# A change to a kernel

A Trainium2 kernel in Tile. Each change is traced through the code before it is run; then its result is given, and at the end why.

## The inputs

From the reference program:

~~~python
D_MODEL = 1024
BATCH = 1
SEQ = 512
DEPTH = 2
DEC_BATCH = 8
DEC_SEQ = 4
PAST_LEN = 4096
PAGE_SIZE = 128
N_META = 16
S5_WIDTH = 768
S5_GROUP = 16
S5_GROUPS = S5_WIDTH // S5_GROUP
S5_STATE = 64
LRU_WIDTH = 768
LRU_BLOCK = 64
LRU_BLOCKS = LRU_WIDTH // LRU_BLOCK
LRU_CONV = 4
LRU_C = 8.0
RET_HEADS = 8
RET_DK = 64
RET_DV = 128
RET_QK = RET_HEADS * RET_DK
RET_V = RET_HEADS * RET_DV
RET_CHUNK = 128
ROPE_BASE = 10000.0
N_BRANCH = 3
D_FF = 2816
FFN_CONV = 3
EPS = 1e-6
IN_SPLITS = (S5_WIDTH, LRU_WIDTH, LRU_WIDTH, RET_QK, RET_QK, RET_V, RET_V, N_BRANCH * D_MODEL)
D_IN = S5_WIDTH + 2 * LRU_WIDTH + 2 * RET_QK + 2 * RET_V + N_BRANCH * D_MODEL
kernel_name = 'hybrid_s5_rglru_retention_step'
F32 = jnp.float32
~~~

The reference program's inputs, by name, type and shape:

~~~text
x_prompt: float32 [1, 512, 1024]
x_sample: float32 [8, 4, 1024]
state_s5_re: float32 [2, 8, 48, 64]
state_s5_im: float32 [2, 8, 48, 64]
state_lru: float32 [2, 8, 768]
cache_lru_conv: float32 [2, 8, 3, 768]
state_ret: float32 [2, 8, 8, 64, 128]
cache_ffn_conv: float32 [2, 8, 2, 2816]
meta_tokens: float32 [16, 1024]
g_pre_mix: float32 [2, 1024]
g_post_mix: float32 [2, 1024]
g_pre_ffn: float32 [2, 1024]
g_post_ffn: float32 [2, 1024]
w_in: float32 [2, 1024, 8448]
s5_a_re: float32 [2, 48, 64]
s5_a_im: float32 [2, 48, 64]
s5_log_step: float32 [2, 48]
s5_b_re: float32 [2, 48, 64, 16]
s5_b_im: float32 [2, 48, 64, 16]
s5_c_re: float32 [2, 48, 16, 64]
s5_c_im: float32 [2, 48, 16, 64]
s5_d: float32 [2, 768]
s5_w_glu: float32 [2, 768, 768]
s5_b_glu: float32 [2, 768]
lru_conv_w: float32 [2, 4, 768]
lru_conv_b: float32 [2, 768]
lru_w_a: float32 [2, 12, 64, 64]
lru_b_a: float32 [2, 768]
lru_w_x: float32 [2, 12, 64, 64]
lru_b_x: float32 [2, 768]
lru_lam: float32 [2, 768]
ret_norm_g: float32 [2, 1024]
w_branch_a: float32 [2, 768, 1024]
w_branch_b: float32 [2, 768, 1024]
w_branch_c: float32 [2, 1024, 1024]
w_out: float32 [2, 1024, 1024]
ffn_w_up: float32 [2, 1024, 5632]
ffn_conv_w: float32 [2, 3, 2816]
ffn_conv_b: float32 [2, 2816]
ffn_w_down: float32 [2, 2816, 1024]
~~~

## The kernel

This version passes the check below. Parts that the changes do not touch are left out, as marked.

~~~python
import math
from contextlib import ExitStack
import numpy as np
import concourse.bass as bass
import concourse.tile as tile
from concourse import mybir
from concourse._compat import with_exitstack
FT = mybir.dt.float32
FR = mybir.dt.float32r
AF = mybir.ActivationFunctionType
OP = mybir.AluOpType
PSUM = bass.MemoryType.PSUM
DRAM = bass.MemoryType.DRAM
DEPTH = 2
D = 1024
NT = 560
NP = 528
H = 280
DFF = 2816
NF = 22
EPS = 1e-6
C = 112
MAGIC = 12582912.0
FGRP = (7, 7, 8)
LPH = (1, 1, 2, 2)
NTC = 6
SWAP = 3
ANGLES = (1, 2, 3, 4, 8, 16, 32, 64, 128, 256, 512)
_VEC = [("g_pre_mix", 8), ("g_post_mix", 8), ("g_pre_ffn", 8), ("g_post_ffn", 8), ("s5_d", 24), ("b_glu", 6),
# ... lines 30 to 35 left out
NVEC = _n
_CST = [("ident", 128), ("cos", NT), ("sin", NT), ("causal", C), ("smask", C), ("rowf", 16), ("kdec", 16), ("kds", 64), ("g1", 16), ("g2", 16),
# ... lines 38 to 42 left out
NCST = _n
def _order():
# ... lines 45 to 48 left out
        for _ in range(LPH[hp]):
# ... lines 50 to 59 left out
    o += [("wo", m) for m in range(8)]
    j0 = 0
    for gi, gn in enumerate(FGRP):
        for j in range(j0, j0 + gn):
            o += [("uf", j), ("gf", j)] if j == SWAP else [("gf", j), ("uf", j)]
        o += [("dn", gi * 8 + m) for m in range(8)]
        j0 += gn
    return o
ORDER = _order()
SIX = ("glu", "ba", "bb")
WA_IDX = {c: i for i, c in enumerate(c for c in ORDER if c[0] not in SIX + ("dn",))}
# ... lines 71 to 73 left out
def tile_hybrid_decoder(ctx: ExitStack, tc: tile.TileContext, I, O, cfg=None):
    nc = tc.nc
    cfg = cfg or {}
    depth = cfg.get("depth", DEPTH)
    clk = dict(V=0.0, A=0.0, G=0.0, P=0.0, D=0.0, set=None, used=0.0)
    SETS = {AF.Tanh: (1, 2), AF.Exp: (3, 1), AF.Gelu_apprx_tanh: (2,), AF.Ln: (3,), AF.Sqrt: (4,)}
    class Paced:
        def __init__(self, engine, key):
            self.engine, self.key = engine, key
        def __getattr__(self, name):
            f, key = getattr(self.engine, name), self.key
            def call(out, *a, **k):
                if name == "preload_act_table_set":
                    if clk["set"] != 3:
                        clk["set"] = 3
                        clk["A"] = max(clk["A"], clk["P"]) + 1.3
                        f(out)
                    return
                n = 1
                for d in out.shape[1:]:
                    n *= d
                if key == "P":
                    src = k["rhs"] if name == "matmul" else out
                    clk["P"] += n * (0.42e-3 if src.dtype == FR else 1.7e-3) + 0.005
                elif key == "D":
                    clk["used"] = max(clk["used"], max(clk["P"], clk["V"], clk["A"]) + 2.5)
                else:
                    if key == "A":
                        c = 0.1 + n * 0.83e-3
                        if name == "activation":
                            t = SETS.get(a[1], ())
                            if t and clk["set"] not in t:
                                c += 1.3
                                clk["set"] = t[0]
                    elif key == "V":
                        c = 0.07 + n * (6.4e-3 if name == "reciprocal" else 1.04e-3)
                    else:
                        c = 0.1 + n * (165e-3 if k.get("op") == OP.pow else 1e-3)
                    clk[key] = max(clk[key], clk["P"]) + c
                    clk["used"] = max(clk["used"], clk[key])
                return f(out, *a, **k)
            return call
    V, A, G, P, SP = (Paced(e, k) for e, k in ((nc.vector, "V"), (nc.scalar, "A"), (nc.gpsimd, "G"), (nc.tensor, "P"), (nc.sync, "D")))
    NHL, NRAW = cfg.get("NHL", 4), cfg.get("NRAW", 2)
    NG, NQ, NX = cfg.get("NG", 45), cfg.get("NQ", 10), cfg.get("NX", 3)
    cpool = ctx.enter_context(tc.tile_pool(name="cpool", bufs=1))
    ring = ctx.enter_context(tc.tile_pool(name="ring", bufs=1))
    gen = ctx.enter_context(tc.tile_pool(name="gen", bufs=1))
    dram = ctx.enter_context(tc.tile_pool(name="dram", bufs=1, space=DRAM))
    pm = ctx.enter_context(tc.tile_pool(name="pm", bufs=1, space=PSUM))
    ctx.enter_context(tc.manual_schedule())
    cnt = [0]
    def nm(name):
        cnt[0] += 1
        return f"{name}_{cnt[0]}"
    used = dict(n=8, side=False)
    def slot(name, dt=FT):
        room(1)
        used["n"] += 1
        return gen.tile([128, NT], dt, name=nm(name), tag="s", bufs=NG)
    def drop(n=1):
        used["n"] -= n
    def pad_tile(name):
        return gen.tile([128, 592], FT, name=nm(name), tag="pad", bufs=3)
    def main_ps():
        return pm.tile([128, 512], FT, name=nm("pm"), tag="m", bufs=4)
    def side_ps(tag="x"):
        return pm.tile([128, 512], FT, name=nm("px"), tag=tag, bufs=2)
    def tt(o, a, b, op=OP.mult, e=V):
        e.tensor_tensor(o, a, b, op=op)
    def ts(o, a, s1, op0, s2=None, op1=None):
        if op1 is None:
            V.tensor_scalar(o, a, s1, None, op0=op0)
        else:
            V.tensor_scalar(o, a, s1, s2, op0=op0, op1=op1)
    def stt(o, a, s, b, op0, op1):
        V.scalar_tensor_tensor(o, a, s, b, op0=op0, op1=op1)
    x0 = []
    for k in range(8):
        x0.append(gen.tile([128, NT], FT, name=f"x{k}", tag="s", bufs=NG))
    vec = [cpool.tile([128, NVEC], FT, name=f"vec{l}") for l in range(depth)]
    SP.dma_start(vec[0], I["vec"][0])
    cst = cpool.tile([128, NCST], FT, name="cst")
    def cc(name):
        o, w = CO[name]
        return cst[:, o:o + w]
    def vv(l, name):
        o, w = VO[name]
        return vec[l][:, o:o + w]
# ... lines 163 to 172 left out
    onesm = cpool.tile([128, 128], FT, name="onesm")
    V.memset(onesm, 1.0 / D)
    epsc = cpool.tile([128, 1], FT, name="epsc")
    V.memset(epsc, EPS)
    etile = cpool.tile([128, 24], FT, name="etile")
    V.memset(etile, math.e)
    mhalf = cpool.tile([128, 10], FT, name="mhalf")
# ... lines 180 to 192 left out
    live, liveX = set(), set()
    st = {"raw": 0, "hi": 0, "next": 0, "pool": None, "ahead": 1}
    def issue_raw(upto):
        while st["raw"] <= min(upto, len(chunks) - 1):
            i = st["raw"]
            src = chunks[i][1]
            t = ring.tile([128, 1024], FT, name=f"wr{i}", tag="raw", bufs=NRAW)
            SP.dma_start(t[:, :src.shape[-1]], src)
            raws[i] = t
            st["raw"] += 1
    def late():
        while lates:
            lates.pop(0)()
    def free_pairs():
        return NHL - len(live) + (NX - len(liveX) if st["pool"] is not None else 0)
    def issue_hi():
        i = st["hi"]
        late()
        issue_raw(i)
        n = chunks[i][1].shape[-1]
        if st["pool"] is not None and len(liveX) < NX:
            liveX.add(i)
            pool, b, x = st["pool"], NX, "x"
        else:
            live.add(i)
            pool, b, x = ring, NHL, ""
        hi = pool.tile([128, 1024], FR, name=f"wh{i}", tag="hi" + x, bufs=b)
        lo = pool.tile([128, 1024], FR, name=f"wl{i}", tag="lo" + x, bufs=b)
        r = raws.pop(i)
        A.copy(hi[:, :n], r[:, :n])
        def lo_part():
            V.tensor_tensor(lo[:, :n], r[:, :n], hi[:, :n].bitcast(FT), op=OP.subtract)
            issue_raw(i + NRAW)
        lates.append(lo_part)
        convs[i] = (hi, lo)
        st["hi"] += 1
    def prefetch():
        while free_pairs() > 0 and st["hi"] < min(len(chunks), st["next"] + st["ahead"]):
            issue_hi()
    def weights(tag):
        i = st["next"]
        assert chunks[i][0][0] == tag, (chunks[i][0], tag)
        st["next"] += 1
        prefetch()
        assert i in convs, (i, live)
        if st["hi"] == i + 1:
            late()
        return i, convs[i]
    def release(i):
        live.discard(i)
        liveX.discard(i)
        convs.pop(i)
    side = []
    SLACK, DEEP, SHALLOW = cfg.get("slack", 0.6), cfg.get("deep", 6.0), cfg.get("shallow", 6.0)
    def start(g, low=False):
        s = [g, clk["P"], low, 0]
        side.append(s)
        return s
    def step(s):
        clk["used"] = clk["P"]
        used["side"] = True
        if cfg.get("verbose") == 2:
            print("step", s[0].__name__, "chunk", st["next"], "P %.1f V %.1f A %.1f ready %.1f" % (clk["P"], clk["V"], clk["A"], s[1]), "used", used["n"])
        try:
            s[3] = next(s[0]) or 0
        except StopIteration:
            side.remove(s)
            return
        finally:
            used["side"] = False
        s[1] = clk["used"] + SLACK
    def pump():
        for s in sorted(side, key=lambda s: s[2]):
            if (s in side and s[1] <= clk["P"] and used["n"] + s[3] <= NG
                    and max(clk["V"], clk["A"]) - clk["P"] < (SHALLOW if s[2] else DEEP)):
                step(s)
    def force(but=None):
        for s in sorted(side, key=lambda s: (s[2], s[1])):
            if s is not but and used["n"] + s[3] <= NG:
                step(s)
                return
        assert False, ("no room", used["n"])
    def room(n):
        while used["n"] + n > NG:
            assert not used["side"]
            force()
    def finish(s, what=""):
        if cfg.get("verbose"):
            print("finish", what, s in side, "chunk", st["next"], "t", clk["P"], clk["V"], clk["A"], used["n"], flush=True)
        while s in side:
            clk["P"] = max(clk["P"], s[1])
            if used["n"] + s[3] > NG:
                force(s)
            else:
                step(s)
    pend = []
    def flush(keep=0):
        while len(pend) > keep:
            pend.pop(0)()
    def split(src, hi, lo, sl, scale=None):
        if scale is None:
            A.copy(hi[:, sl], src[:, sl])
            V.tensor_tensor(lo[:, sl], src[:, sl], hi[:, sl].bitcast(FT), op=OP.subtract)
        else:
            A.activation(hi[:, sl], src[:, sl], AF.Copy, scale=scale)
            V.scalar_tensor_tensor(lo[:, sl], src[:, sl], scale, hi[:, sl].bitcast(FT), op0=OP.mult, op1=OP.subtract)
    HS = [slice(0, H), slice(H, NT)]
    ALL = slice(0, NT)
    def wd(h):
        return HS[h].stop - HS[h].start
    def both():
        return slice(HS[0].start, NT)
    def half(w, rhs, h, evac):
        whi, wlo = w
        n = len(rhs)
        ps = main_ps()[:, :wd(h)]
        for k, (xh, xl) in enumerate(rhs):
            ws = slice(k * 128, k * 128 + 128)
            P.matmul(ps, lhsT=whi[:, ws], rhs=xh[:, HS[h]], start=k == 0, stop=False)
            P.matmul(ps, lhsT=whi[:, ws], rhs=xl[:, HS[h]], start=False, stop=False)
            P.matmul(ps, lhsT=wlo[:, ws], rhs=xh[:, HS[h]], start=False, stop=k == n - 1)
            if k == (n - 1) // 2 and n > 2:
                flush()
                pump()
# ... lines 317 to 320 left out
    def unit(tag, rhs, evac, done=None):
        i, w = weights(tag)
        for h in range(2):
            half(w, rhs, h, evac)
        release(i)
        if done is not None:
            pend.append(done)
    def halves_apart(units, between):
        held = []
# ... lines 330 to 335 left out
        for i, w, rhs, evac, done in held:
            half(w, rhs(), 1, evac)
            release(i)
            prefetch()
            if done is not None:
                pend.append(done)
    def in_turn(units):
        for tag, rhs, evac, done in units:
            unit(tag, rhs(), evac, done)
    def log_exp():
        A.preload_act_table_set("natural_log_exp_and_others")
    def rstd(acc, h, r, by=None):
        s, n = HS[h], wd(h)
        r = r[:, s]
        ps = side_ps()[:, :n]
        P.matmul(ps, lhsT=onesm, rhs=acc[:, s], start=True, stop=True)
        yield 1
        t = slot("rt")[:, :n]
        if by is not None:
            tt(ps, ps, by[:, s])
            tt(ps, ps, by[:, s])
# ... lines 357 to 361 left out
        stt(r, t, -3.0, r, OP.add, OP.mult)
        if by is not None:
            tt(r, r, by[:, s])
        drop()
    def sq_of(src, h, ps=None):
        q = slot("sq")
        A.activation(q[:, :wd(h)], src[:, HS[h]] if ps is None else ps, AF.Square)
        return q
    def acc_sq(acc, q, h, first):
        s = HS[h]
        if first:
            V.tensor_copy(acc[:, s], q[:, :wd(h)])
        else:
            tt(acc[:, s], acc[:, s], q[:, :wd(h)], OP.add)
        drop()
    def scaled_split(x, k, hs, g, h):
        s = HS[h]
        if hs[k] is None:
            hs[k] = (slot("hh", FR), slot("hl", FR))
        A.activation(hs[k][0][:, s], x[:, s], AF.Copy, scale=g[:, k:k + 1])
        stt(hs[k][1][:, s], x[:, s], g[:, k:k + 1], hs[k][0][:, s].bitcast(FT), OP.mult, OP.subtract)
    def chain(N, h, src, f, g, sums, by, dst):
        s, n = HS[h], wd(h)
        yield 5
# ... lines 386 to 419 left out
    def until(N, what, h):
        while N[what] < h:
            c = next(c for c in N["gens"] if c in side)
            clk["P"] = max(clk["P"], c[1])
            if used["n"] + c[3] > NG:
                force(c)
            else:
                step(c)
    def norm_of(hs, g):
        return dict(hs=hs, g=g, sums=slot("sums"), r=slot("rn"), split=-1, ready=-1, gens=[])
    def by_column(N, h, out, ps, cols=None):
        until(N, "ready", h)
        tt(out, ps, N["r"][:, HS[h]] if cols is None else cols(N["r"][:, HS[h]]))
    def s5_prep(l, p):
        def t24(name, n=24):
            return cpool.tile([128, n], FT, name=f"{name}{l}", tag=name)
# ... lines 436 to 516 left out
        tt(t1, nr, li)
        tt(ci, ci, t1, OP.subtract)
        tt(ci, ci, den)
        yield 0
# ... lines 521 to 524 left out
        tt(v3(t2), v3(bim), b3(ci))
        tt(bbr, bbr, t2[:, :384], OP.subtract)
        yield 0
        tt(v3(bbi), v3(bim), b3(cr))
# ... lines 529 to 532 left out
        def table(name, n, bases):
# ... lines 534 to 539 left out
            for j in bases:
                m = min(w, n - w)
                br, bi = (x[:, j * 24:j * 24 + 24, None].to_broadcast([128, 24, m]) for x in (cs, sn))
                u3 = u[:, :24 * m].rearrange("p (a m) -> p a m", m=m)
                tt(r3[:, :, w:w + m], r3[:, :, 0:m], br)
                tt(u3, i3[:, :, 0:m], bi)
                tt(r3[:, :, w:w + m], r3[:, :, w:w + m], u3, OP.subtract)
                tt(i3[:, :, w:w + m], i3[:, :, 0:m], br)
                tt(u3, r3[:, :, 0:m], bi)
# ... lines 549 to 551 left out
            p[name] = (r3, i3)
        yield from table("tB", 16, (3, 4, 5, 6))
        yield from table("tA", 9, (7, 8, 9, 10))
        hn, t8 = t24("hn", 384), t2
        w3 = lambda a, j: a[:, j * 192:j * 192 + 192].rearrange("p (a s) -> p a s", s=8)
        a4r, a4i = (x[:, 72:96, None].to_broadcast([128, 24, 8]) for x in (ar, ai))
        tt(w3(hn, 0), w3(h0, 0), a4r)
        tt(w3(t8, 0), w3(h0, 1), a4i)
        tt(hn[:, 0:192], hn[:, 0:192], t8[:, 0:192], OP.subtract)
        tt(w3(hn, 1), w3(h0, 0), a4i)
        tt(w3(t8, 0), w3(h0, 1), a4r)
# ... lines 563 to 568 left out
    def s5_gen(l, sp, p, ud, zd, qt):
        X = {}
        Bk = [sp.tile([128, 256], FT, name=nm("Bk")) for j in range(2)]
        CA = [[sp.tile([128, 320], FT, name=nm("CA")) for j in range(2)] for i in range(2)]
        Dt = [sp.tile([128, 256], FT, name=nm("Dt")) for i in range(2)]
        for t in Bk + CA[0] + CA[1] + Dt:
            G.memset(t, 0.0)
        def build_T(n):
            a0 = 2 * n
            Ar, Ai = (t[:, a0:a0 + 2, :, None].to_broadcast([128, 2, 9, 16]) for t in p["tA"])
            Br, Bi = (t[:, a0:a0 + 2, None, :].to_broadcast([128, 2, 9, 16]) for t in p["tB"])
            Tc, Ts, u = qt("Tc"), qt("Ts"), qt("Tu")
            f = lambda t: t.rearrange("p (a x y) -> p a x y", a=2, x=9)
            tt(f(Tc), Ar, Br)
            tt(f(u), Ai, Bi)
            tt(Tc, Tc, u, OP.subtract)
            u = qt("Tu")
            tt(f(Ts), Ar, Bi)
            tt(f(u), Ai, Br)
            tt(Ts, Ts, u, OP.add)
            X[n] = dict(T=(Tc, Ts))
        def cmul_bd(dst, j0, nj, src, coef, conj):
            (sr, si), (pr, pi) = src, coef
            w = nj * 32
            t = [qt("cm") for _ in range(4)]
            f = lambda a: a[:, :w].rearrange("p (a j i) -> p a j i", a=2, i=16)
            S = lambda a: a[:, :, None, :].to_broadcast([128, 2, nj, 16])
            K = lambda a: a[:, :, :, None].to_broadcast([128, 2, nj, 16])
            tt(f(t[0]), S(sr), K(pr))
            tt(f(t[1]), S(si), K(pi))
            tt(f(t[2]), S(sr), K(pi))
            tt(f(t[3]), S(si), K(pr))
            for g in range(2):
                s = slice(64 * g, 64 * g + 64)
                d = lambda a: a.rearrange("p (a j g i) -> p a j g i", a=2, g=2, i=16)[s, :, j0:j0 + nj, g, :]
                if conj:
                    tt(d(dst[0]), f(t[0])[s], f(t[1])[s], OP.add)
                    tt(d(dst[1]), f(t[3])[s], f(t[2])[s], OP.subtract)
                else:
                    tt(d(dst[0]), f(t[0])[s], f(t[1])[s], OP.subtract)
                    tt(d(dst[1]), f(t[2])[s], f(t[3])[s], OP.add)
        def pair16(t, n):
            return t[:, 32 * n:32 * n + 32].rearrange("p (a i) -> p a i", i=16)
        def put_bd(dst, j0, src):
            for j in range(2):
                for g in range(2):
                    s = slice(64 * g, 64 * g + 64)
                    A.copy(dst[j].rearrange("p (a j g i) -> p a j g i", a=2, g=2, i=16)[s, :, j0, g, :], src[j][s])
        def build_B(n):
            a0 = 2 * n
            bb = [pair16(t, n) for t in p["bb"]]
            put_bd(Bk, 3, bb)
            br = [qt("br") for _ in range(2)]
            for j in range(2):
                f = lambda t: t[:, :256].rearrange("p (a k x) -> p a k x", a=2, k=4)
                A.copy(f(br[j]), f(Bk[j])[:, :, 3, None, :].to_broadcast([128, 2, 4, 32]))
            X[n]["br"] = br
            rev = [x.rearrange("p (j a) -> p a j", a=24)[:, a0:a0 + 2, 2::-1] for x in (p["ar"], p["ai"])]
            cmul_bd(Bk, 0, 3, bb, rev, False)
        def build_C(n):
            a0 = 2 * n
            c2 = [pair16(t, n) for t in p["c"]]
            put_bd(CA[n % 2], 0, c2)
            co = [x.rearrange("p (j a) -> p a j", a=24)[:, a0:a0 + 2, :] for x in (p["ar"], p["ai"])]
            cmul_bd(CA[n % 2], 1, 4, c2, co, True)
        def pe_W(n):
            ca = CA[n % 2]
            pt, pk = side_ps("z"), side_ps("z")
            for j in range(2):
                for a in range(2):
                    o = (j * 2 + a) * 128
                    P.transpose(pt[:, o:o + 128], Bk[j][:, a * 128:a * 128 + 128], ident)
            for a in range(2):
                for j in range(2):
                    P.matmul(pk[:, a * 128:a * 128 + 128], lhsT=X[n]["br"][j][:, a * 128:a * 128 + 128],
                             rhs=ca[j][:, a * 160:a * 160 + 128], start=j == 0, stop=j == 1)
            X[n]["pW"] = (pt, pk)
        def evac_W(n):
            pt, pk = X[n].pop("pW")
            W1 = [qt("W1") for _ in range(2)]
            A.copy(W1[0][:, :256], pt[:, 0:256])
            A.copy(W1[1][:, :256], pt[:, 256:512])
            d = Dt[n % 2].rearrange("p (a x) -> p a x", a=2)
            k3 = pk[:, :256].rearrange("p (a x) -> p a x", a=2)
            for k in range(4):
                s = slice(32 * k, 32 * k + 32)
                A.copy(d[s, :, 32 * k:128], k3[s, :, 0:128 - 32 * k])
            X[n]["W1"] = W1
        def load_V(m):
            v3 = slot("V").rearrange("p (a c) -> p a c", c=140)
            for k in range(4):
                SP.dma_start(v3[32 * k:32 * k + 32], ud[m].rearrange("(a q) k c -> k q a c", q=32)[k])
            X["V", m] = v3
        def V2(n, a):
            return X["V", n // 2][:, (n % 2) * 2 + a, :]
        k3 = lambda t: t[:, :282].rearrange("p (a c) -> p a c", a=2)
        g3 = lambda t: t[:, :264].rearrange("p (a c) -> p a c", a=2)
        f3 = lambda t: t[:, :280].rearrange("p (a c) -> p a c", a=2)
        def pe_Y(n):
            py = side_ps("z")
            hr, hi = X[n]["H"]
            ca, d = CA[n % 2], Dt[n % 2]
            for a in range(2):
                o = py[:, a * 140:a * 140 + 140]
                P.matmul(o, lhsT=ca[0][:, a * 160 + 32:a * 160 + 160], rhs=k3(hr)[:, a, 0:140], start=True, stop=False)
                P.matmul(o, lhsT=ca[1][:, a * 160 + 32:a * 160 + 160], rhs=k3(hi)[:, a, 0:140], start=False, stop=False)
                P.matmul(o, lhsT=d[:, a * 128:a * 128 + 128], rhs=V2(n, a), start=False, stop=True)
            X[n]["py"] = py
        def evac_Y(n):
            py = X[n]["py"]
            z = qt("z")
            for a in range(2):
                stt(z[:, a * 140:a * 140 + 140], V2(n, a), vv(l, "s5_d")[:, 2 * n + a:2 * n + a + 1],
                    py[:, a * 140:a * 140 + 140], OP.mult, OP.add)
            A.activation(z[:, :280], z[:, :280], AF.Gelu_apprx_tanh)
            X[n]["z"] = z
        def put_z(n):
            SP.dma_start(zd[n // 2][:, (n % 2) * 2:(n % 2) * 2 + 2, :], f3(X[n]["z"]))
            X.pop(n)
            if n % 2:
                X.pop(("V", n // 2))
                drop()
        yield 1
        load_V(0)
        build_T(0)
        yield 0
        build_B(0)
        yield 0
        build_C(0)
        yield 0
        pe_W(0)
        yield 0
        evac_W(0)
        t0 = clk["P"]
        for n in range(12):
            while clk["P"] < t0 + n * cfg.get("pace", 0):
                yield 0
            yield 0
            m, x = n // 2, X[n]
            a0 = 2 * n
            psr, psi = side_ps("z"), side_ps("z")
            for ps, w in ((psr, x["W1"][0]), (psi, x["W1"][1])):
                for a in range(2):
                    P.matmul(ps[:, a * 140:a * 140 + 140], lhsT=w[:, a * 128:a * 128 + 128], rhs=V2(n, a), start=True, stop=True)
            x.pop("W1")
            yield 0
            Tc, Ts = (t.rearrange("p (a c) -> p a c", a=2)[:, :, 0:132] for t in x["T"])
            Sr, Si = f3(psr)[:, :, 8:140], f3(psi)[:, :, 8:140]
            t1, t2, t3, t4 = (qt("r") for _ in range(4))
            tt(g3(t1), Sr, Tc)
            tt(g3(t4), Sr, Ts)
            tt(g3(t2), Si, Ts)
            tt(g3(t3), Si, Tc)
            hn = p["hn"]
            for j, ps in enumerate((psr, psi)):
                o = hn[:, j * 192 + a0 * 8:j * 192 + a0 * 8 + 16].rearrange("p (a s) -> p a s", s=8)
                tt(o, o, f3(ps)[:, :, 0:8], OP.add)
            yield 0
            tt(t1[:, :264], t1[:, :264], t2[:, :264], OP.add)
            tt(t3[:, :264], t3[:, :264], t4[:, :264], OP.subtract)
            yield 0
            zr, zi = t2, t4
            for a in range(2):
                e4 = p["E"][:, 72 + a0 + a:73 + a0 + a].to_broadcast([128, 132])
                for z, q in ((zr, t1), (zi, t3)):
                    V.tensor_tensor_scan(z[:, a * 132:a * 132 + 132], e4, q[:, a * 132:a * 132 + 132], 0.0, op0=OP.mult, op1=OP.add)
            hr, hi = qt("Hr"), qt("Hi")
            x["H"] = (hr, hi)
            for j, t in enumerate((hr, hi)):
                G.memset(k3(t)[:, :, 8:9], 0.0)
                A.copy(k3(t)[:, :, 0:8], p["h0"][:, j * 192 + a0 * 8:j * 192 + a0 * 8 + 16].rearrange("p (a s) -> p a s", s=8))
            if n:
                pe_Y(n - 1)
            yield 1
            if n % 2 == 0 and m + 1 < 6:
                load_V(m + 1)
            tt(g3(t1), g3(zr), Tc)
            tt(g3(t3), g3(zi), Ts)
            tt(k3(hr)[:, :, 9:141], g3(t1), g3(t3), OP.subtract)
            yield 0
            tt(g3(t1), g3(zr), Ts)
            tt(g3(t3), g3(zi), Tc)
            tt(k3(hi)[:, :, 9:141], g3(t1), g3(t3), OP.add)
            for j, t in enumerate((hr, hi)):
                A.copy(p["fin"][:, j * 24 + a0:j * 24 + a0 + 2], k3(t)[:, :, 140])
            if n:
                yield 0
                evac_Y(n - 1)
                yield 0
                put_z(n - 1)
            if n + 1 < 12:
                yield 0
                build_T(n + 1)
                yield 0
                build_B(n + 1)
                yield 0
                build_C(n + 1)
                yield 0
                pe_W(n + 1)
                yield 0
                evac_W(n + 1)
        yield 0
        pe_Y(11)
        yield 0
        evac_Y(11)
        yield 0
        put_z(11)
        SP.dma_start(O["s5p"][l], p["fin"])
        SP.dma_start(O["s5s"][l], p["hn"])
    def lru_prep(l, q):
        def t6(name, n=6):
            return cpool.tile([128, n], FT, name=f"{name}{l}", tag=name)
# ... lines 781 to 784 left out
        e, s, z, r, m = t6("le"), t6("lls"), t6("lz"), t6("lrr"), t6("lm")
        stt(e, lam, -1.0, lam, OP.mult, OP.max)
        ts(e, e, -1.0, OP.mult)
        G.tensor_tensor(e, etile[:, :6], e, op=OP.pow)
# ... lines 789 to 798 left out
        stt(r, r, 1.0, s, OP.add, OP.mult)
        ts(m, lam, -1.0, OP.mult, 0.0, OP.max)
        stt(r, r, 2.0, m, OP.mult, OP.add)
        sp2, ha, hx = t6("sp2"), t6("ha"), t6("hx")
# ... lines 803 to 809 left out
    def lru_gen(l, q, j, xp, X, before):
        raw = ring.tile([128, 256], FT, name=nm("lwr"), tag="lwr", bufs=1)
# ... lines 812 to 826 left out
        yield 2
        while before is not None and not before["gated"]:
            yield 2
        hi = ring.tile([128, 256], FR, name=nm("lwh"), tag="lwh", bufs=1)
        lo = ring.tile([128, 256], FR, name=nm("lwl"), tag="lwl", bufs=1)
        A.copy(hi, raw)
        xh, xl = slot("xch", FR), slot("xcl", FR)
        V.tensor_copy(xh, xc)
        tt(xl, xc, xh.bitcast(FT), OP.subtract)
        tt(lo, raw, hi.bitcast(FT), OP.subtract)
        yield 2
        tr, ti = slot("ltr"), slot("lti")
        for t, wo, b in ((tr, 0, q["ha"]), (ti, 128, q["hx"])):
            pss = [main_ps()[:, :H] for _ in range(2)]
            for h, ps in enumerate(pss):
                s = slice(h * H, h * H + H)
                P.matmul(ps, lhsT=hi[:, wo:wo + 128], rhs=xh[:, s], start=True, stop=False)
                P.matmul(ps, lhsT=hi[:, wo:wo + 128], rhs=xl[:, s], start=False, stop=False)
                P.matmul(ps, lhsT=lo[:, wo:wo + 128], rhs=xh[:, s], start=False, stop=True)
            def evac(t=t, b=b, pss=pss):
                for h, ps in enumerate(pss):
                    A.activation(t[:, h * H:h * H + H], ps, AF.Tanh, bias=b[:, j:j + 1], scale=0.5)
                X["evac"] = X.get("evac", 0) + 1
            pend.append(evac)
            n = X.get("evac", 0)
            yield 0
            while X.get("evac", 0) == n:
                yield 0
        X["gated"] = True
        drop(2)
        sp2, sm2 = q["sp2"][:, j:j + 1], q["sm4"][:, j:j + 1]
# ... lines 858 to 894 left out
    def ret_gen(l, hp, T, ycd, rp, before):
        kf, qf = T["k"], T["q"]
        hs = slice(2 * hp, 2 * hp + 2)
        def swapped(t):
            s = slot("rs")
            for a, b in ((0, 32), (32, 0), (64, 96), (96, 64)):
                SP.dma_start(s[a:a + 32], t[b:b + 32])
            return s
        def vs(c, h):
            return T["v"][c // 2][:C, (c % 2) * 256 + h * 128:(c % 2) * 256 + h * 128 + 128]
# ... lines 905 to 916 left out
        while before is not None and before in side:
# ... lines 918 to 969 left out
        S = rp["S"]
# ... lines 971 to 981 left out
        of = []
        def outs(c, po):
            M = C if c < 4 else 80
# ... lines 985 to 996 left out
        def stats(c0, n, po):
            of.append(slot("of"))
            A.copy(of[-1][:C, :n * 256], po[:C, :n * 256])
            for i in range(2 * n):
                V.bn_stats(bn[:C, (c0 * 2 + i) * 6:(c0 * 2 + i) * 6 + 6], po[:C, i * 128:i * 128 + 128])
# ... lines 1002 to 1072 left out
    xmid = dram.tile([128, 8, NT], FT, name="xmid")
    xnext = dram.tile([128, 8, NT], FT, name="xnext")
    def strided_evac(dst4, ps, h, op=A.copy):
        if h == 0:
            op(dst4[:, :, 8:78], ps, lambda a: a.rearrange("p (c k) -> p k c", k=4))
        else:
            op(dst4[:, :, 78:140], ps, lambda a: a[:, :248].rearrange("p (c k) -> p k c", k=4))
            op(dst4[:, :, 0:8], ps, lambda a: a[:, 248:280].rearrange("p (c k) -> p k c", k=4))
    def pad_evac(t, ps, h, hist, N):
        w = hist + 4
        s = HS[h]
        if h == 0:
            by_column(N, h, t[:, hist + s.start:hist + s.stop], ps)
        else:
            n = NP - s.start
            by_column(N, h, t[:, hist + s.start:hist + NP], ps[:, :n], lambda a: a[:, :n])
            v = lambda a: a[:, n:].rearrange("p (s t) -> p s t", t=4)
            by_column(N, h, t[:, hist + NP:hist + NP + 8 * w].rearrange("p (s t) -> p s t", t=w)[:, :, hist:], v(ps), v)
# ... lines 1091 to 1094 left out
            def ev(h, ps, box=box):
                if "t" not in box:
                    box["t"] = slot("u").rearrange("p (k c) -> p k c", k=4)
                strided_evac(box["t"], ps, h, lambda o, ps, f: by_column(N, h, o, f(ps), f))
            def done(box=box, m=m):
                def put():
                    yield 0
                    SP.dma_start(ud[m], box.pop("t"))
                    drop()
                puts.append(start(put()))
            us.append(("u", lambda: N["hs"], ev, done))
        return us
    def k_or_q(T, n, hs):
        def ev(h, ps):
            if n not in T:
                T[n] = slot(n + "f")
            A.copy(T[n][:, HS[h]], ps)
        return (n, lambda: hs, ev, None)
# ... lines 1113 to 1115 left out
        def then():
            until(N, "split", 1)
            between()
            st["pool"] = None
            st["ahead"] = NHL + NX
# ... lines 1121 to 1131 left out
    udd = [[dram.tile([128, 4, 140], FT, name=f"ud{l}_{m}") for m in range(6)] for l in range(depth)]
    TT = [dict() for _ in range(depth)]
    preps = []
    def start_preps(l, low):
        preps[:] = [start(s5_prep(l, pp[l]), low), start(lru_prep(l, qq[l]), low)]
# ... lines 1137 to 1150 left out
    with ExitStack() as ph:
        st["pool"] = ph.enter_context(tc.tile_pool(name="boot", bufs=1))
        N = norm_of([None] * 8, vv(0, "g_pre_mix"))
# ... lines 1154 to 1164 left out
        def u0_between():
            drop(8)
            SP.dma_start(cst, I["cst"])
            for l in range(1, depth):
                SP.dma_start(vec[l], I["vec"][l])
                ts(vec[l][:, 0:32], vec[l][:, 0:32], -0.5, OP.mult)
            start_preps(0, False)
        first_units(N, udd[0], TT[0], u0_between)
        x0 = None
    for l in range(depth):
# ... lines 1175 to 1177 left out
        with ExitStack() as ph:
            sp = ph.enter_context(tc.tile_pool(name=f"s5p{l}", bufs=1))
            def hslot(name):
                return sp.tile([128, 288], FT, name=nm(name), tag="q", bufs=NQ)
            zd = [dram.tile([128, 4, 140], FT, name=f"zd{l}_{m}") for m in range(6)]
            yd = [dram.tile([128, NT], FT, name=f"yd{l}_{m}") for m in range(6)]
            ycd = [dram.tile([128, NT], FT, name=f"ycd{l}_{m}") for m in range(8)]
            def s5_all():
                while preps[0] in side or any(u in side for u in puts):
                    yield 0
                yield from s5_gen(l, sp, p, udd[l], zd, hslot)
            s5 = start(s5_all(), True)
            rp = dict(qd=sp.tile([128, 64], FT, name=f"qd{l}"), qm=[sp.tile([128, 448], FT, name=f"qm{l}{h}") for h in range(2)],
                      kd4=sp.tile([128, 128], FT, name=f"kd4{l}"), k4=sp.tile([128, 128], FT, name=f"k4{l}"),
                      fin=sp.tile([128, 128], FT, name=f"fin{l}"),
                      S=[sp.tile([128, 256], FT, name=f"S{l}{c}") for c in range(4)],
                      bn=sp.tile([128, 60], FT, name=f"bn{l}"), mv=sp.tile([128, 20], FT, name=f"mv{l}"),
                      rn=sp.tile([128, 10], FT, name=f"rn{l}"), nb=sp.tile([128, 10], FT, name=f"nb{l}"))
# ... lines 1196 to 1203 left out
            rtok = sp.tile([128, 5], FT, name=f"rtok{l}")
# ... lines 1205 to 1207 left out
            def lru_units(j):
# ... lines 1209 to 1214 left out
                X = dict(yd=yd[j], gated=False)
                bef = lx[-1][0] if lx else None
                def go():
                    X["gen"] = start(lru_gen(l, q, j, xp, X, bef))
                unit("xb", hs, lambda h, ps: pad_evac(xp, ps, h, 3, N), go)
                def ev(h, ps):
                    if h == 0:
                        X["g"] = slot("gb")
                    by_column(N, h, ps, ps)
                    A.activation(X["g"][:, HS[h]], ps, AF.Gelu_apprx_tanh)
# ... lines 1225 to 1227 left out
            for hp in range(4):
                T = TT[l] if hp == 0 else {}
# ... lines 1230 to 1249 left out
                            def ev(ps=ps, c0=c0, c1=c, T=T):
                                T["v"].append(slot("v"))
                                for i in range(c1 - c0 + 1):
                                    A.activation(T["v"][-1][:C, i * 256:i * 256 + 256], ps[:C, i * 256:i * 256 + 256], AF.Copy,
                                                 scale=rtok[:C, c0 + i:c0 + i + 1])
# ... lines 1255 to 1262 left out
                    def ev(h, ps, box=box):
                        if h == 0:
                            box["t"] = slot("sg")
                        t = box["t"][:, HS[h]]
                        by_column(N, h, ps, ps)
                        A.activation(t, ps, AF.Tanh, scale=0.5)
                        stt(t, t, 1.0, ps, OP.add, OP.mult)
# ... lines 1270 to 1275 left out
                def ev(h, ps):
                    if "t" not in box:
                        box["t"] = new("tg")
                    t = box["t"]
                    by_column(N, h, ps, ps)
                    if n == "ta":
                        strided_evac(t.rearrange("p (k c) -> p k c", k=4), ps, h,
                                     lambda o, ps, f: A.activation(o, f(ps), AF.Tanh, scale=0.5))
                    else:
                        A.activation(t[:, HS[h]], ps, AF.Tanh, scale=0.5)
                unit(n, hs, ev)
                return box
            def load_split(srcs, out, scale=None):
                for src in srcs:
                    yield 3
                    t = slot("y")
                    SP.dma_start(t, src)
                    yield 2
                    a, b = slot("yh", FR), slot("yl", FR)
                    split(t, a, b, ALL, scale)
                    drop()
                    out.append((a, b))
# ... lines 1298 to 1305 left out
                def ev(h, ps, m=m):
                    t = mt[m] = box[m]["t"]
                    stt(t[:, HS[h]], t[:, HS[h]], 1.0, ps, OP.add, OP.mult)
# ... lines 1309 to 1322 left out
                def ev(h, ps, m=m, box=box):
                    stt(ps, box["t"][:, HS[h]], 1.0, ps, OP.add, OP.mult)
                    tt(mt[m][:, HS[h]], mt[m][:, HS[h]], ps, OP.add)
# ... lines 1326 to 1331 left out
        with ExitStack() as ph:
            glp = ph.enter_context(tc.tile_pool(name=f"glu{l}", bufs=1))
            def gslot(name, dt=FT):
                return glp.tile([128, NT], dt, name=nm(name), tag="g", bufs=13)
# ... lines 1336 to 1342 left out
            def split_z():
                for t in zt:
                    yield 2
                    a, b = slot("zh", FR), slot("zl", FR)
                    split(t, a, b, ALL)
                    zh.append((a, b))
# ... lines 1349 to 1352 left out
                def ev(h, ps, m=m):
                    A.activation(ps, ps, AF.Tanh, bias=p["hg"][:, m:m + 1], scale=0.5)
                    stt(zt[m][:, HS[h]], ps, 1.0, zt[m][:, HS[h]], OP.add, OP.mult)
# ... lines 1356 to 1366 left out
            def split_m(i):
                a, b = slot("mh", FR), slot("ml", FR)
                split(mt[i], a, b, ALL, 0.5)
                drop()
                mh[i] = (a, b)
            for m in range(8):
                def ev(h, ps, m=m):
                    stt(ps, ta[m]["t"][:, HS[h]], 1.0, ps, OP.add, OP.mult)
                    for lo, hi, c0, c1 in ((0, NP, 8, 140), (NP, NT, 0, 8)):
                        uv = mt[m][:, lo:hi].rearrange("p (c k) -> p k c", k=4)[:, 2 * h:2 * h + 2, :]
                        tt(uv, uv, ps.rearrange("p (k c) -> p k c", k=2)[:, :, c0:c1], OP.add)
                def done(m=m):
                    if m < 2:
                        drop()
                    split_m(m)
# ... lines 1382 to 1390 left out
        with ExitStack() as ph:
            st["pool"] = fp = ph.enter_context(tc.tile_pool(name=f"ffn{l}", bufs=1))
# ... lines 1393 to 1402 left out
            def out_unit(m):
                def ev(h, ps):
                    if ft[m] is None:
                        ft[m] = slot("fo")
                    A.copy(ft[m][:, HS[h]], ps)
                    acc_sq(acc, sq_of(None, h, ps), h, m == 0)
                return ("wo", lambda: mh, ev, None)
# ... lines 1410 to 1413 left out
            def put_mid(t, k, h):
                SP.dma_start(xmid[:, k, HS[h]], t[:, HS[h]])
            def put_next(t, k, h):
                SP.dma_start(xnext[:, k, HS[h]], t[:, HS[h]])
            def put_y(t, k, h):
                a, b = max(HS[h].start, 16), HS[h].stop
                SP.dma_start(O["y"][:, k * (NT - 16) + a - 16:k * (NT - 16) + b - 16], t[:, a:b])
            N = M = norm_of(mh, vv(l, "g_pre_ffn"))
            def mid(h):
                N["gens"].append(start(chain(M, h, xsrc, ft, gpo, acc, None, put_mid)))
# ... lines 1424 to 1428 left out
            ch = fp.tile([128, 44 * 8], FT, name=f"fch{l}")
            SP.dma_start(ch, I["ffnc"][l])
            oc = fp.tile([128, 22 * 18], FT, name=f"foc{l}")
# ... lines 1432 to 1449 left out
            def up_units(j, apart):
                B = {}
                def ev_g(h, ps):
                    if h == 0:
                        gp = B["gp"] = pad_tile("gp")
                        V.memset(gp[:, c0:c0 + 2], 0.0)
                        A.copy(gp[:, 530:578].rearrange("p (s t) -> p s t", t=6)[:, :, 0:2],
                               ch[:, j * 16:j * 16 + 16].rearrange("p (s t) -> p s t", t=2))
                    pad_evac(B["gp"], ps, h, 2, M)
                def put(src, sl):
                    tt(B["t"][:, sl], B["t"][:, sl], src)
                    split(B["t"], *fh[j], sl)
                def both_in():
                    fh[j] = (slot("fh", FR), slot("fl", FR))
                    put(B["u"][:, both()], both())
                    drop(2)
                def done_g():
                    t = slot("ga")
                    conv_act(j, B.pop("gp"), t)
                    B["t"] = t
                    if B.get("full"):
                        both_in()
                def ev_u(h, ps):
                    if apart:
                        if h == 0:
                            B["u"] = slot("uf")
                        A.copy(B["u"][:, HS[h]], ps)
                        return
                    if h == 0:
                        fh[j] = (slot("fh", FR), slot("fl", FR))
                    put(ps, HS[h])
                def done_u():
                    if not apart:
                        drop()
                    elif "t" in B:
                        both_in()
                    else:
                        B["full"] = True
# ... lines 1488 to 1491 left out
            def up_between():
                until(M, "split", 1)
                drop(9)
            halves_apart(ups[:nah], up_between)
            nxt = nah
            for gi, gn in enumerate(FGRP):
# ... lines 1498 to 1508 left out
                def dn_unit(m):
                    def ev(h, ps, gi=gi, final=final):
                        s = HS[h]
                        if gi == 0:
                            if h == 0:
                                part[m] = slot("part")
                            A.copy(part[m][:, s], ps)
                        else:
                            tt(part[m][:, s], part[m][:, s], ps, OP.add)
                        if final:
                            acc_sq(facc, sq_of(part[m], h), h, m == 0)
                    return ("dn", lambda r=rhs_d: r, ev, None)
# ... lines 1521 to 1528 left out
                N = None if last else norm_of(rhs_d, vv(l + 1, "g_pre_mix"))
                def end(h):
                    g = start(chain(N, h, xmid, part, gpf, facc, M["r"], put_y if last else put_next))
                    if not last:
                        N["gens"].append(g)
                    return g
# ... lines 1535 to 1541 left out
                    def end_between():
                        drop(10)
                        start_preps(l + 1, True)
                    first_units(N, udd[l + 1], TT[l + 1], end_between)
def _pack(inp):
# ... lines 1547 to 1552 left out
    def tiles(W, cols):
        K = W.shape[0] // 128
        return W[:, cols].reshape(K, 128, -1).transpose(1, 0, 2).reshape(128, -1)
# ... lines 1556 to 1561 left out
    for l in range(DEPTH):
        cs = lambda o, m: slice(o + m * 128, o + m * 128 + 128)
        W = g("w_in")[l]
# ... lines 1565 to 1586 left out
        put("s5_d", np.tile(g("s5_d")[l].reshape(24, 32).T, (4, 1)))
# ... lines 1588 to 1614 left out
    pos = np.concatenate([np.arange(NP), np.tile(4096 + np.arange(4), 8)]).astype(f)
    inv = (10000.0 ** (-np.arange(32) / 32.0)).astype(f)
    ang = (pos[None, :] * inv[:, None]).astype(f).astype(np.float64)
    put("cos", np.tile(np.cos(ang), (4, 1)).astype(f))
# ... lines 1619 to 1665 left out
_OUT = {"y": (128, 8 * (NT - 16)), "s5p": (DEPTH, 128, 48), "s5s": (DEPTH, 128, 384), "lruh": (DEPTH, 128, 54), "lruc": (DEPTH, 128, 162),
        "retp": (DEPTH, 4, 128, 128), "rets": (DEPTH, 8, 128, 512), "ffnc": (DEPTH, 128, 396)}
def _unpack(r):
    c = np.ascontiguousarray
    y = r["y"].reshape(128, 8, NT - 16).transpose(2, 1, 0).reshape(NT - 16, D)
    s5p = r["s5p"].reshape(DEPTH, 2, 64, 2, 24).transpose(3, 0, 4, 1, 2).reshape(2, DEPTH, 1, 48, 64)
    s5s = r["s5s"].reshape(DEPTH, 2, 64, 2, 24, 8).transpose(3, 0, 5, 4, 1, 2).reshape(2, DEPTH, 8, 48, 64)
    lh = r["lruh"].reshape(DEPTH, 128, 6, 9).transpose(0, 3, 2, 1).reshape(DEPTH, 9, 768)
    lc = r["lruc"].reshape(DEPTH, 128, 6, 9, 3).transpose(0, 3, 4, 2, 1).reshape(DEPTH, 9, 3, 768)
    rp = r["retp"].reshape(DEPTH, 1, 8, 64, 128)
    rs = r["rets"].reshape(DEPTH, 8, 2, 64, 4, 128).transpose(0, 4, 2, 1, 3, 5).reshape(DEPTH, 8, 8, 64, 128)
    fc = r["ffnc"].reshape(DEPTH, 128, 22, 9, 2).transpose(0, 3, 4, 2, 1).reshape(DEPTH, 9, 2, DFF)
    return (c(y[None, :NP - 16]), c(y[NP - 16:].reshape(8, 4, D)), c(s5p[0]), c(s5p[1]), c(lh[:, :1]), c(lc[:, :1]), c(rp), c(fc[:, :1]),
            c(s5s[0]), c(s5s[1]), c(lh[:, 1:]), c(lc[:, 1:]), c(rs), c(fc[:, 1:]))
def kernel(**inputs):
    import concourse.bacc as _bacc
    from concourse.bass_utils import run_bass_kernel_spmd as _run
    nc = _bacc.Bacc("TRN2", target_bir_lowering=False, num_devices=1)
    arrays = _pack(inputs)
    I = {k: nc.dram_tensor(f"in_{k}", a.shape, FT, kind="ExternalInput").ap() for k, a in arrays.items()}
    O = {k: nc.dram_tensor(f"out_{k}", s, FT, kind="ExternalOutput").ap() for k, s in _OUT.items()}
    with tile.TileContext(nc) as tc:
        tile_hybrid_decoder(tc, I, O)
    r = _run(nc, [{f"in_{k}": a for k, a in arrays.items()}], core_ids=[0])
    return _unpack({k: np.asarray(r.results[0][f"out_{k}"]) for k in _OUT})
~~~

## The check

Each version is built for the chip and then run in the instruction-level simulator with its race detector on. The run must end, and the outputs must be finite and agree with the reference within bounds. A version can fail by a data race, a semaphore race, a deadlock, NaN or inf, wrong values, a read of memory that it has not written, or a refusal by the build. The simulator fills memory that was never written with NaN and refuses most reads of bytes that still belong to an earlier tile. Tile gives a tile its slot at its first write; tiles of one tag take their slots in the order in which the code first writes them, while other ready work may be reordered; a deadlock over slots is found when the kernel is built.

## Change 1, to the kernel above

~~~diff
--- before.py
+++ after.py
@@ -114,8 +114,8 @@
                 return f(out, *a, **k)
             return call
     V, A, G, P, SP = (Paced(e, k) for e, k in ((nc.vector, "V"), (nc.scalar, "A"), (nc.gpsimd, "G"), (nc.tensor, "P"), (nc.sync, "D")))
-    NHL, NRAW = cfg.get("NHL", 4), cfg.get("NRAW", 2)
-    NG, NQ, NX = cfg.get("NG", 45), cfg.get("NQ", 10), cfg.get("NX", 3)
+    NHL, NRAW = cfg.get("NHL", 3), cfg.get("NRAW", 2)
+    NG, NQ, NX = cfg.get("NG", 46), cfg.get("NQ", 14), cfg.get("NX", 4)
     cpool = ctx.enter_context(tc.tile_pool(name="cpool", bufs=1))
     ring = ctx.enter_context(tc.tile_pool(name="ring", bufs=1))
     gen = ctx.enter_context(tc.tile_pool(name="gen", bufs=1))
@@ -280,11 +280,12 @@
         if cfg.get("verbose"):
             print("finish", what, s in side, "chunk", st["next"], "t", clk["P"], clk["V"], clk["A"], used["n"], flush=True)
         while s in side:
-            clk["P"] = max(clk["P"], s[1])
-            if used["n"] + s[3] > NG:
-                force(s)
+            t = min((t for t in side if t is s or t[2] and s[2]), key=lambda t: t[1])
+            clk["P"] = max(clk["P"], t[1])
+            if used["n"] + t[3] > NG:
+                force(t)
             else:
-                step(s)
+                step(t)
     pend = []
     def flush(keep=0):
         while len(pend) > keep:
@@ -586,27 +587,21 @@
             tt(f(Ts), Ar, Bi)
             tt(f(u), Ai, Br)
             tt(Ts, Ts, u, OP.add)
-            X[n] = dict(T=(Tc, Ts))
+            X[n]["T"] = (Tc, Ts)
         def cmul_bd(dst, j0, nj, src, coef, conj):
             (sr, si), (pr, pi) = src, coef
             w = nj * 32
-            t = [qt("cm") for _ in range(4)]
+            t = [qt("cm") for _ in range(2)]
             f = lambda a: a[:, :w].rearrange("p (a j i) -> p a j i", a=2, i=16)
             S = lambda a: a[:, :, None, :].to_broadcast([128, 2, nj, 16])
             K = lambda a: a[:, :, :, None].to_broadcast([128, 2, nj, 16])
-            tt(f(t[0]), S(sr), K(pr))
-            tt(f(t[1]), S(si), K(pi))
-            tt(f(t[2]), S(sr), K(pi))
-            tt(f(t[3]), S(si), K(pr))
-            for g in range(2):
-                s = slice(64 * g, 64 * g + 64)
-                d = lambda a: a.rearrange("p (a j g i) -> p a j g i", a=2, g=2, i=16)[s, :, j0:j0 + nj, g, :]
-                if conj:
-                    tt(d(dst[0]), f(t[0])[s], f(t[1])[s], OP.add)
-                    tt(d(dst[1]), f(t[3])[s], f(t[2])[s], OP.subtract)
-                else:
-                    tt(d(dst[0]), f(t[0])[s], f(t[1])[s], OP.subtract)
-                    tt(d(dst[1]), f(t[2])[s], f(t[3])[s], OP.add)
+            for j in range(2):
+                tt(f(t[0]), S((sr, si)[j]), K(pr))
+                tt(f(t[1]), S((si, sr)[j]), K(pi))
+                for g in range(2):
+                    s = slice(64 * g, 64 * g + 64)
+                    d = dst[j].rearrange("p (a j g i) -> p a j g i", a=2, g=2, i=16)[s, :, j0:j0 + nj, g, :]
+                    tt(d, f(t[0])[s], f(t[1])[s], OP.add if conj == (j == 0) else OP.subtract)
         def pair16(t, n):
             return t[:, 32 * n:32 * n + 32].rearrange("p (a i) -> p a i", i=16)
         def put_bd(dst, j0, src):
@@ -688,23 +683,41 @@
             if n % 2:
                 X.pop(("V", n // 2))
                 drop()
+        zb = dict(n=0, Y=-1, N=0)
+        def bank(n):
+            while zb["n"] + n > 2:
+                yield 0
+            zb["n"] += n
+        def ahead():
+            for n in range(12):
+                while n > zb["N"] + 1:
+                    yield 0
+                X[n] = {}
+                yield 0
+                build_B(n)
+                while zb["Y"] < n - 2:
+                    yield 0
+                yield 0
+                build_C(n)
+                yield 0
+                yield from bank(2)
+                pe_W(n)
+                yield 0
+                evac_W(n)
+                zb["n"] -= 2
+                yield 0
+                build_T(n)
+                X[n]["ready"] = True
+        st5 = start(ahead(), True)
         yield 1
         load_V(0)
-        build_T(0)
-        yield 0
-        build_B(0)
-        yield 0
-        build_C(0)
-        yield 0
-        pe_W(0)
-        yield 0
-        evac_W(0)
-        t0 = clk["P"]
         for n in range(12):
-            while clk["P"] < t0 + n * cfg.get("pace", 0):
+            yield 0
+            while "ready" not in X.get(n, ()):
                 yield 0
-            yield 0
+            yield from bank(2)
             m, x = n // 2, X[n]
+            zb["N"] = n
             a0 = 2 * n
             psr, psi = side_ps("z"), side_ps("z")
             for ps, w in ((psr, x["W1"][0]), (psi, x["W1"][1])):
@@ -723,7 +736,12 @@
             for j, ps in enumerate((psr, psi)):
                 o = hn[:, j * 192 + a0 * 8:j * 192 + a0 * 8 + 16].rearrange("p (a s) -> p a s", s=8)
                 tt(o, o, f3(ps)[:, :, 0:8], OP.add)
+            zb["n"] -= 2
             yield 0
+            if n:
+                yield from bank(1)
+                pe_Y(n - 1)
+                zb["Y"] = n - 1
             tt(t1[:, :264], t1[:, :264], t2[:, :264], OP.add)
             tt(t3[:, :264], t3[:, :264], t4[:, :264], OP.subtract)
             yield 0
@@ -738,7 +756,9 @@
                 G.memset(k3(t)[:, :, 8:9], 0.0)
                 A.copy(k3(t)[:, :, 0:8], p["h0"][:, j * 192 + a0 * 8:j * 192 + a0 * 8 + 16].rearrange("p (a s) -> p a s", s=8))
             if n:
-                pe_Y(n - 1)
+                evac_Y(n - 1)
+                zb["n"] -= 1
+                put_z(n - 1)
             yield 1
             if n % 2 == 0 and m + 1 < 6:
                 load_V(m + 1)
@@ -751,22 +771,6 @@
             tt(k3(hi)[:, :, 9:141], g3(t1), g3(t3), OP.add)
             for j, t in enumerate((hr, hi)):
                 A.copy(p["fin"][:, j * 24 + a0:j * 24 + a0 + 2], k3(t)[:, :, 140])
-            if n:
-                yield 0
-                evac_Y(n - 1)
-                yield 0
-                put_z(n - 1)
-            if n + 1 < 12:
-                yield 0
-                build_T(n + 1)
-                yield 0
-                build_B(n + 1)
-                yield 0
-                build_C(n + 1)
-                yield 0
-                pe_W(n + 1)
-                yield 0
-                evac_W(n + 1)
         yield 0
         pe_Y(11)
         yield 0
~~~

### Trace

1. The diff in order.
 - Constants: NHL 4→3 (tags "hi"/"lo" in ring), NG 45→46 (tag "s"), NQ 10→14 (tag "q"), NX 3→4 (tags "hix"/"lox").
 - `finish`: steps the earliest of `s` and, if `s` is low, any low generator.
 - `build_T`: adds a key to an existing `X[n]`.
 - `cmul_bd`: two "cm" tiles instead of four, one output component at a time.
 - `s5_gen`: a counter `zb`, a generator `bank`, and a second generator `ahead` that runs build_B, build_C, pe_W, evac_W and build_T. The old preamble and loop tail go.
 - Main loop: waits for `"ready"`, takes PSUM tag "z" through `bank`, issues `pe_Y(n-1)` before the scans and `evac_Y`/`put_z` after the H seeds.

2. Space, in bytes per partition. A hi/lo pair is 2·4096 = 8192. Permanent change: −8192 + 2240 = −5952. The s5 phase adds 4·288·4 = 4608, net −1344. The glu phase only gains room. The boot and ffn phases add one x pair, net +2240. Is ffn now too large? Against the old permanent base, new ffn prints 4·8192 + 1408 + 1584 − 5952 = 29808. The old s5 phase prints 11520 + 2048 + 5120 + 2048 + 9892 (`rp` and `rtok`) = 30628, and it fitted. Some lines of both phases are left out, so this is strong but not complete evidence.

3. Weight pairs. `free_pairs` gives NHL + NX = 7 with a pool, both before and after, so a `halves_apart` that holds up to seven is unharmed. Without a pool it falls from 4 to 3. `unit` holds one and releases it; `live` never exceeds 3 because `prefetch` tests `free_pairs() > 0`, which matches `bufs=NHL`. The v section between 1230 and 1249 is left out, and how many chunks it holds cannot be seen. A residual doubt remains there.

4. `cmul_bd` arithmetic. j=0: t0 = sr·pr, t1 = si·pi; `conj == (j == 0)` gives add when conj, subtract otherwise. The old code did the same. j=1: t0 = si·pr, t1 = sr·pi; conj gives subtract, si·pr − sr·pi, the old t3 − t2; non-conj gives add, the old t2 + t3. The j=1 products overwrite t0/t1 after the j=0 reads; those are tracked tile accesses on one tile. Operand shapes and partition slices are unchanged. Values hold.

5. Names and keys. `ahead` sets `X[n] = {}` before build_B writes `X[n]["br"]`; pe_W, evac_W and build_T add to the same dict, then `"ready"`. Main polls `X.get(n, ())`, so a missing entry is harmless. `put_z(n-1)` pops entry n−1, which `ahead` has finished with. Each key is written before main reads it.

6. Could the generators wait on each other for ever? n=0: `0 > zb["N"] + 1` is false with N=0, and Y=−1 is not below −2. n=1: 1 > 1 is false, and −1 < −1 is false, so it may run at once. n=2 waits for N=1, set in main's trip 1, then for Y ≥ 0, set by `zb["Y"] = n - 1` in that same trip. n=11 needs N=10 and Y=9; trip 10 sets both. While waiting for Y, `ahead` holds no bank. Every bank holder reaches its decrement without asking for another. No cycle.

7. PSUM tag "z" has two buffers. `ahead` takes 2 for pt/pk and frees after `evac_W`; main takes 2 for psr/psi and frees after the `hn` additions, their last read; main takes 1 for py and frees after `evac_Y`, the last read. The sum never exceeds 2 in code order. The final `pe_Y(11)` takes none, but `ahead` ended before trip 11 began and psr/psi of trip 11 are done. Tags m 4, x 2, z 2 still total eight banks. Accumulation inside py remains consecutive per a, and Tile orders the engines on a bank.

8. Reused SBUF buffers. `build_C(n)` overwrites `CA[n % 2]`, read by `pe_Y(n-2)`; does it come later in code? `while zb["Y"] < n - 2` closes it. `evac_W(n)` writes `Dt[n % 2]` after that same gate. Bk is single, but pe_W(n−1) and its br copies precede build_B(n) inside one generator. The untouched zero blocks survive.

9. Tag "q", 14 slots; code-order lifetimes matter. Main trip n: T(n) 2, r 4, H(n−1) 2 until pe_Y, then H(n) 2, plus z 1 at evac_Y. `ahead` for n+1: before the Y gate opens at most br 2 + cm 2; afterwards br 2 + cm 2 again in `build_C`, then W1 2, then T 2 and Tu 1. Before pe_Y: 2+4+2+4 = 12. At evac_Y: 2+4+2+1, and even with W1 2 and T 2 counted, 13. At the later build_T: 8+5 = 13. The next item of `ahead` cannot start before N moves, and W1(n+1) dies at the next psr/psi. Never above 14. The old count peaks at 2+4+2+2 = 10, the old NQ, so no other user of the tag is implied.

10. H and V. `pe_Y(n-1)` in trip n follows the H(n−1) writes at the end of trip n−1: columns 0:8, 8, 9:141 are all written and 0:140 read. `put_z(n-1)` now drops V before `load_V(m + 1)`; its last reader, `evac_Y(n-1)`, is just above. `load_V` still follows `yield 1`, so the room assertion in `slot` is met. z is computed by V and A before the SP DMA of the same tile, a tracked dependency.

11. `finish` and `force`. A spinner gets `s[1] = clk["P"] + 0.6`, and `finish` raises P to the chosen time, so the minimum moves on to the other generator. In `room`, P does not advance, so `force` could repeatedly pick a spinning `ahead` if no non-low generator fits. Non-low ones sort first, and earlier spin loops had the same shape. It needs a full budget with only s5 able to free V; nothing printed shows that occurring. It stays a small build-time hang risk.

12. Weighing: no fault is established. The riskiest new access is `build_C(n)` over CA while `pe_Y(n-2)` may still need it, closed by the `zb["Y"]` wait. What remains is the hidden v section with three pairs, and `force` spinning. The forecast is a pass.

Verdict before the run: it passes the check (chance of passing: 83 in 100).

### Result

The version passed the check.

## Why change 1 passed

A near version deadlocked:

~~~text
DeadlockException: Deadlock detected!
Tile wr26_2356 (needed by I-2357, InstDMACopy from kernel.py::114) is waiting for a slot of tag 'raw' of pool 'ring' (bufs=2); all of that tag's slots are held by wr24_2145, wr25_2260.
Tile Tu_202_2272 (needed by I-2274, InstTensorTensor from kernel.py::114) is waiting for a slot of tag 'q' of pool 's5p0' (bufs=10); all of that tag's slots are held by Hi_190_2182, Hr_189_2181, Tc_160_1928, Tc_199_2266, Ts_161_1929, Ts_200_2267, r_170_1984, r_171_1985, r_172_1986, r_173_1987.
[cut]
~~~

From that version to this one:

~~~diff
--- before.py
+++ after.py
@@ -115,6 +115,6 @@
             return call
     V, A, G, P, SP = (Paced(e, k) for e, k in ((nc.vector, "V"), (nc.scalar, "A"), (nc.gpsimd, "G"), (nc.tensor, "P"), (nc.sync, "D")))
-    NHL, NRAW = cfg.get("NHL", 4), cfg.get("NRAW", 2)
-    NG, NQ, NX = cfg.get("NG", 45), cfg.get("NQ", 10), cfg.get("NX", 3)
+    NHL, NRAW = cfg.get("NHL", 3), cfg.get("NRAW", 2)
+    NG, NQ, NX = cfg.get("NG", 46), cfg.get("NQ", 14), cfg.get("NX", 4)
     cpool = ctx.enter_context(tc.tile_pool(name="cpool", bufs=1))
     ring = ctx.enter_context(tc.tile_pool(name="ring", bufs=1))
~~~

The riskiest place is tag `"q"`: `ahead` now builds trip n+1 while trip n still holds its tiles. What keeps it right is `NQ` = 14.

Trip n holds T 2, r 4 and, after the seeds, H 2. `ahead` can add W1 2, T 2 and one `Tu`, giving 13. A `z` still in its DMA makes 14, and it frees without `Tu`.

The near version differs only in the printed constants and has 10 slots. Its holders are Tc and Ts twice, four r and H: 4 + 4 + 2 = 10. `Tu_202` waits. Trip n's T and r are freed by V work coded after `build_T`, and H by `pe_Y(n)` on the Tensor engine, which reads what that V work writes, so the wait closes on itself (likely, from V's in-order queue). No W1 is listed; this account does not explain that. `wr26` waiting on `raw` is likely a consequence, since `lo_part` also runs on V. `NHL`, `NX` and `NG` changed too, so changing `NQ` alone is not run.

The rule comes from the message and the code order: every slot of a tag is held when a new tile is first written, and the work that would free one waits behind that write. The old kernel's 10 sufficed because `build_T(n + 1)` came after the rotation, the last reader of trip n's T and r. The deadlock gives no program, so nothing reaches a chip.

The trace in hindsight. The forecast was right. Step 9 decided it: its counts of 12, 13 and 13, and the old peak of 2+4+2+2 = 10, agree with a recount. A pending `z` beside `Tu` makes 14, still within "Never above 14". The run settles the doubts left open in steps 2 (space), 3 (the hidden v section with three pairs) and 11 (`force` spinning), for this build. Steps 2 and 3 rested partly on left-out lines, and step 9's "no other user of the tag is implied" was an inference. The second risk, `build_C` over `CA`, is absent: `while zb["Y"] < n - 2` stands in the passing version.

To carry over. When a generator is made to build the next trip's tiles while the current trip's are live, recount every tag's live tiles in code order against its `bufs`, including temporaries whose release is coded later on the same engine.
